# A change to a kernel

A Trainium2 kernel in raw Bass. Each change is traced through the code before it is run; then its result is given, and at the end why.

## The inputs

From the reference program:

~~~python
D_MODEL = 1024
BATCH = 1
SEQ = 256
DEPTH = 2
N_MIXERS = 4
EPS = 1e-6
Q_BLOCK = 128
CHUNK = 128
MLA_HEADS = 8
MLA_NOPE = 128
MLA_ROPE = 64
MLA_V = 128
MLA_Q_LORA = 384
MLA_KV_LORA = 256
ROPE_THETA = 10000.0
DIFF_HEADS = 8
DIFF_HD = D_MODEL // (2 * DIFF_HEADS)
MLSTM_HEADS = 8
MLSTM_QK = D_MODEL // 2 // MLSTM_HEADS
MLSTM_V = D_MODEL // MLSTM_HEADS
RET_HEADS = D_MODEL // 256
RET_QK = 256
RET_V = 2 * D_MODEL // RET_HEADS
FFN_HIDDEN = 2816
CONV_W = 3
DEPTH_2 = 1
HEAD_DIM = 64
MOBA_HEADS = 8
MOBA_BLOCK = 256
MOBA_TOPK = 3
DSA_HEADS = 8
DSA_MAX_TOPK = 256
IDX_HEADS = 8
IDX_DIM = 64
N_GROUPS = 4
EXPERTS_PER_GROUP = 8
N_EXPERTS = N_GROUPS * EXPERTS_PER_GROUP
EXPERT_TOPK = 2
EXPERT_FF = 512
DISPATCH_BLOCK = 256
Q_CHUNK = 128
RMS_EPS = 1e-6
NEG = -1e30
MOBA_WIDTH = MOBA_HEADS * HEAD_DIM
DSA_WIDTH = DSA_HEADS * HEAD_DIM
IDX_SCALE = (IDX_HEADS * IDX_DIM) ** -0.5
IN_COLS = sum(IN_SIZES)
SPLIT_POINTS = tuple(int(v) for v in np.cumsum(IN_SIZES)[:-1])
def setup_inputs(seed=0):
    out = dict(first_inputs(seed))
    for name, value in second_inputs(seed + 1).items():
        if name != "x":
            out[name + "_2"] = value
    return out
def setup_inputs(seed=0):
    import zlib
    import numpy as np
    out = dict(_drawn_inputs(seed))
    spreads = {}
    factors = {'ffn_conv_b': 3.262,
     'diff_subln_g': 3.859,
     'g_mix_2': 4.96,
     'g_ffn_2': 4.033,
     'b_group_2': 8.0,
     'b_expert_2': 8.0,
     'g_final_2': 2.836}
    for name, (base, spread) in spreads.items():
        noise = np.random.default_rng([zlib.crc32(name.encode()), seed]).standard_normal(out[name].shape)
        drawn = base * np.exp(spread * noise) if base else spread * noise
        out[name] = __import__('jax').numpy.asarray(drawn.astype(out[name].dtype))
    for name, factor in factors.items():
        out[name] = (out[name] * factor).astype(out[name].dtype)
    return out
~~~

## The kernel

This version passes the check below. Parts that the changes do not touch are left out, as marked.

~~~python
from contextlib import ExitStack
import numpy as np
import concourse.bass as bass
from concourse import mybir
F32 = mybir.dt.float32
F32R = mybir.dt.float32r
I32 = mybir.dt.int32
ALU = mybir.AluOpType
ACT = mybir.ActivationFunctionType
AX = mybir.AxisListType.X
P = 128
S = 256
NT = S // P
D = 1024
KT = D // P
EPS = 1e-6
NEG = -1e30
QL, KVL = 384, 256
MH, MN, MR = 8, 128, 64
MLA_SCALE = float(MN + MR) ** -0.5
DH = 8
HD = 64
HD_SCALE = float(HD) ** -0.5
F = 2816
FT = F // P
FM = FT // 2
LAM_INIT = 0.8 - 0.6 * float(np.exp(-0.3))
TOPK = min(256, S // 4)
IDX_SCALE = float(8 * 64) ** -0.5
NE, EF = 32, 512
NG, EPG = 4, 8
CAP = 64
ROUNDS = S // CAP
NP = NE // 2
PIECE = 2048
RING = 6
PARTS = 3
SLOT = 4096
SLOTS = 6
C_ID, C_TRI, C_ONE, C_IOTA = 0, 128, 256, 384
C_DIST = 448
C_CAUS = C_DIST + NT * S
C_COS = C_CAUS + NT * S
C_SIN = C_COS + NT * HD
C_END = C_SIN + NT * HD
def constants():
# ... lines 47 to 54 left out
    for t in range(NT):
# ... lines 56 to 59 left out
        c[:, C_COS + t * HD:C_COS + (t + 1) * HD] = np.tile(np.cos(ang), 2)
# ... lines 61 to 63 left out
STAGES = {"mla_att": (MH, 1, 0), "diff_att": (DH, 2, 4), "moba_att": (8, 1, 4), "dsa_att": (8, 1, 4)}
# ... lines 65 to 109 left out
def build(nc, A, cst, out):
    G, W = plan()
    ctx = ExitStack()
    with ctx:
        def sb(name, shape, dt=F32):
            return ctx.enter_context(nc.sbuf_tensor(name, shape, dt))
        def sem(name):
            return ctx.enter_context(nc.semaphore(name))
        bank = [ctx.enter_context(nc.psum_tensor(f"bank{b}", [P, 512], F32)) for b in range(8)]
        with nc.sbuf_tensor("raw", [P, RING, PIECE], F32) as raw, \
                nc.sbuf_tensor("high", [P, PARTS, PIECE], F32R) as high, \
                nc.sbuf_tensor("low", [P, PARTS, PIECE], F32R) as low:
            pass
        ring = sb("ring", [P, SLOTS, SLOT])
        cs = sb("cs", [P, C_END])
        prow = sb("prow", [P, 5, P])
        subT = sb("subT", [P, 1])
        convT = sb("convT", [P, 2, 4, 2, FT])
        gpre, gpost = sb("gpre", [P, D]), sb("gpost", [P, D])
        wr = sb("wr", [P, KT, NG + NE])
        br = sb("br", [P, NG + NE])
        lamp = sb("lamp", [P, 4, HD])
        h = sb("h", [P, NT, D])
        xn = sb("xn", [P, NT, D])
        xh, xl = sb("xh", [P, KT, S], F32R), sb("xl", [P, KT, S], F32R)
        hh, hl = sb("hh", [P, 4, S], F32R), sb("hl", [P, 4, S], F32R)
        st = sb("st", [P, 64])
        att = sb("att", [P, 4, 2, 2, 2])
        room = sb("room", [P, 11648])
        def view(at, n):
            return room[:, at:at + n]
        def r3(ap, **k):
            return ap.rearrange("p (a b) -> p a b", **k)
        qT, kT = r3(view(0, 2048), b=S), r3(view(2048, 2048), b=S)
        vtok = r3(view(4096, 2048), b=D)
        otok = r3(view(6144, 2048), b=D)
        sc_sb = view(8192, 2048).rearrange("p (c j t k) -> p c j t k", c=2, j=2, t=NT)
        rt = r3(view(8192, 1024), b=512)
        qrT = r3(view(9216, 1024), b=S)
        rr = r3(view(10240, 1024), b=512)
        pT = view(10240, 1024).rearrange("p (c k q) -> p c k q", c=2, k=NT)
        krT = view(11264, 256)
        scratch = view(11520, 128)
        pr_sb = xn[:, :, :].rearrange("p a (b c) -> p (a b) c", c=NT * S)
        def prob(hd, j, maps, t, k0=0, n=S):
            return pr_sb[:, (maps * hd + j) % 4, t * S + k0:t * S + k0 + n]
# ... lines 156 to 162 left out
        relu = r3(view(6144, 1024), b=NT * S)
        score = sb("score", [P, NT, S])
        selm = r3(prow[:, 0:4, :].rearrange("p a b -> p (a b)"), b=S)
        work = [score[:, :, :], selm]
# ... lines 167 to 181 left out
        xT = r3(view(8192, 2048), b=S)
        flag = sb("flag", [P, 1], I32)
        wi, top8 = sb("wi", [P, NT, 8]), sb("top8", [P, NT, 8])
        ss_o, rs_o = sb("ss_o", [P, 16]), sb("rs_o", [P, 16])
        w8 = rb[:, 0:8]
        r_top = [rb[:, 8 + 2 * n:10 + 2 * n] for n in range(5)]
# ... lines 188 to 190 left out
        r_sel = r3(rb[:, 112:128], b=EPG)
        r_prod = rb[:, 128:192].rearrange("p (t g e) -> p t g e", t=NT, g=NG)
        bank_full = [sem(f"bank_full{b}") for b in range(8)]
        bank_moved = [sem(f"bank_moved{b}") for b in range(8)]
        arrived = [[sem(f"arrived{c}_{a}") for a in range(2)] for c in range(SLOTS)]
        halves_used = sem("halves_used")
        piece_here = [sem(f"piece_here{b}") for b in range(RING)]
        high_ready, low_ready, pieces_used = sem("high_ready"), sem("low_ready"), sem("pieces_used")
        x_high = sem("x_high")
        gpre_here, gpost_here = sem("gpre_here"), sem("gpost_here")
        s_const, s_tables, s_rows, s_x, s_gains, s_mla = (
            sem(n) for n in ("s_const", "s_tables", "s_rows", "s_x", "s_gains", "s_mla"))
        vec = sem("vec")
        h_ready, h_squares = sem("h_ready"), sem("h_squares")
        xn_ready = sem("xn_ready")
        down_squares, down_ready = sem("down_squares"), sem("down_ready")
        roped = sem("roped")
        post_squares = sem("post_squares")
        neg_max, exped, probs = sem("neg_max"), sem("exped"), sem("probs")
        o_ready, scored, mixed_ready = sem("o_ready"), sem("scored"), sem("mixed_ready")
        lam_dots, lam_exps = sem("lam_dots"), sem("lam_exps")
        up_full, centre, conv_done = sem("up_full"), sem("centre"), sem("conv_done")
        conv_step, g_squared, g_inner, tanhed, g_half, hid_high, hid_ready = (
            sem(n) for n in ("conv_step", "g_squared", "g_inner", "tanhed", "g_half", "hid_high", "hid_ready"))
        params_set, ffn_full = sem("params_set"), sem("ffn_full")
        logits_max, logits_exp, mask_ready, flag_ready = (
            sem(n) for n in ("logits_max", "logits_exp", "mask_ready", "flag_ready"))
        sel_ready, selg_ready, xg_full, xg_ready, h1_full, h3_full, silu_ready, hidden_ready = (
            sem(n) for n in ("sel_ready", "selg_ready", "xg_full", "xg_ready", "h1_full", "h3_full",
                             "silu_ready", "hidden_ready"))
        hidT_full, hidT_ready, sgT_full, sgT_ready, y_full, y_ready, pos_step, moe_full = (
            sem(n) for n in ("hidT_full", "hidT_ready", "sgT_full", "sgT_ready", "y_full", "y_ready",
                             "pos_step", "moe_full"))
        zeros_ready = sem("zeros_ready")
        out_ready, stored = sem("out_ready"), sem("stored")
        def full(eng, g):
            eng.wait_ge(bank_full[g % 8], g // 8 + 1)
        def moved(eng, g):
            eng.wait_ge(bank_moved[g % 8], g // 8 + 1)
        def slot(c, k, n):
            return ring[:, c, 0:k * n].rearrange("p (k n) -> p k n", k=k)
        def parts(p, k, n):
            return [x[:, p % PARTS, 0:k * n].rearrange("p (k n) -> p k n", k=k) for x in (high, low)]
# ... lines 234 to 241 left out
        WIDTH = [PIECE] * W["end"]
# ... lines 243 to 245 left out
        TILES = [(t, 0) for t in range(NT)]
        TILE_HALVES = [(t, q) for t in range(NT) for q in range(2)]
        HALVES = [(t, q) for q in range(2) for t in range(NT)]
        block = ctx.enter_context(nc.Block())
        @block.sync
        def _(sp):
            def load(p, moves, turn=0):
                if p >= RING:
                    sp.wait_ge(low_ready, p - RING + 1 + RING * turn)
                for dst, src in moves:
                    sp.dma_start(dst, src).then_inc(piece_here[p % RING], 16)
            def weights(p, w, pieces):
                w = w.rearrange("(k p) n -> p k n", p=P)
                for k0, k, c0, n in pieces:
# ... lines 260 to 263 left out
                    p += 1
            def rows_on(dst, src):
                sp.dma_start(dst, src.rearrange("(r m) -> r m", m=P)).then_inc(s_rows, 16)
            def pre_gains(n, src):
                if n:
# ... lines 269 to 300 left out
            def square(p, w):
                weights(p, w, [(k, 2, 0, D) for k in range(0, w.shape[0] // P, 2)])
# ... lines 303 to 310 left out
            def ffn(l, behind):
                b = W[f"ffn{l}"]
                ffn_up(b, l, 0)
                ffn_up(b + 1, l, 1)
                for m in range(1, 3):
                    ffn_up(b + 3 * m - 1, l, 2 * m)
                    ffn_up(b + 3 * m, l, 2 * m + 1)
                    ffn_down(b + 3 * m + 1, l, m - 1)
                behind()
                with sp.Fori(0, 4) as i:
                    for s in range(2):
                        ffn_up(b + 8 + 3 * s, l, 4 * i + (6 + 2 * s), i)
                        ffn_up(b + 9 + 3 * s, l, 4 * i + (7 + 2 * s), i)
                        ffn_down(b + 10 + 3 * s, l, 2 * i + (2 + s), i)
                ffn_down(b + 32, l, 10)
# ... lines 326 to 404 left out
        def _(pe):
# ... lines 406 to 414 left out
            def end(ins, g):
                ins.then_inc(bank_full[g % 8], 1)
# ... lines 417 to 420 left out
            def transposes(g, blocks):
# ... lines 422 to 429 left out
                end(ins, g)
            def x_transposed(name, site):
                for q in range(2):
                    for t in range(NT):
                        pe.wait_ge(xn_ready, 4 * site + 2 * q + t + 1)
                        transposes(G[name] + 2 * q + t, [xn[:, t, P * k:P * k + P] for k in range(4 * q, 4 * q + 4)])
                for t in range(NT):
                    moved(pe, G[name] + t)
                late.extend([G[name] + 2, G[name] + 3])
# ... lines 439 to 441 left out
            WAIT = 44
# ... lines 443 to 480 left out
            def square_out(name, p0, x):
                by_token(G[name], p0, x, [2] * (x[0].shape[1] // 2), [512, 512], order=lambda c, t: 2 * t + c)
            def attention(name, q_of, k_of, values, by_tokens, ready, between=None):
                heads, maps, _ = STAGES[name]
                sc, tr, ou, _ = attention_groups(name, G[name])
                for g in ready:
                    moved(pe, g)
                for s in range(heads + 3):
                    if s < heads:
                        for j in range(maps):
                            b = begin(sc[s, j])
                            for t in range(NT):
                                qs, ks = q_of(s, j), k_of(s, j)
                                for n in range(len(qs)):
                                    ins = pe.matmul(b[:, t * S:t * S + S], qs[n][:, t * P:t * P + P], ks[n],
                                                    start=n == 0, stop=n == len(qs) - 1)
                                    if t == 0:
                                        behind(ins)
                            end(ins, sc[s, j])
                    if s == 1 and between:
                        between()
                    if 2 <= s < heads + 2:
                        hd = s - 2
                        pe.wait_ge(probs, att_done[0] + hd + 1)
                        b = begin(tr[hd])
                        for k in range(NT):
                            for t in range(NT):
                                ins = pe.transpose(b[:, k * S + t * P:k * S + t * P + P],
                                                   prob(hd, 0, maps, t, k * P, P), ident)
                        end(ins, tr[hd])
                    if s >= 3:
                        hd = s - 3
                        moved(pe, tr[hd])
                        b = begin(ou[hd])
                        if by_tokens:
                            for t in range(NT):
                                for k in range(NT):
                                    ins = pe.matmul(b[:, t * P:t * P + P], pT[:, hd % 2, k, t * P:t * P + P],
                                                    values(hd, k), start=k == 0, stop=k == NT - 1)
                        else:
                            v = [values(hd, k) for k in range(NT)]
                            m = v[0].shape[1]
                            at = 64 * (hd % 2) if m == 64 else 0
                            for k in range(NT):
                                ins = pe.matmul(b[at:at + m, 0:S], v[k], pT[:, hd % 2, k, :],
                                                start=k == 0, stop=k == NT - 1)
                        end(ins, ou[hd])
                att_done[0] += heads
# ... lines 529 to 532 left out
            X = (xh, xl)
# ... lines 534 to 591 left out
            def ffn(l):
                b = W[f"ffn{l}"]
                n0 = l * FT
                def up(p, j, turn=0):
                    pe.wait_ge(low_ready, p + 1 + RING * turn)
                    w = [y[:, p % PARTS, :].rearrange("p (k a n) -> p k a n", a=2, n=P) for y in (high, low)]
                    for a in range(2):
                        for k in range(KT):
                            k_tile(k)
                            first, ins = product(bank[j % 4][:, a * S:a * S + S], [y[:, k, a, :] for y in w],
                                                 [y[:, k, :] for y in X], k == 0, k == KT - 1)
                            behind(first)
                    ins.then_inc(up_full, 1)
                    owed[0] += 1
                def down(p, j, n, turn=0, start=False, stop=False):
                    pe.wait_ge(low_ready, p + 1 + RING * turn)
                    w = parts(p, 2, D)
                    for x in range(2):
                        pe.wait_ge(hid_ready, n + (n0 + 1 + x))
                        for t in range(NT):
                            for hf in range(2):
                                first, ins = product(bank[4 + 2 * t + hf][:, :],
                                                     [y[:, (j + x) % 4, t * P:t * P + P] for y in (hh, hl)],
                                                     [y[:, x, 512 * hf:512 * hf + 512] for y in w],
                                                     start and x == 0, stop and x == 1)
                                behind(first)
                                if stop and x == 1:
                                    ins.then_inc(ffn_full, 1)
                    owed[0] += 1
                up(b, 0)
                up(b + 1, 1)
                for m in range(1, 3):
                    up(b + 3 * m - 1, 2 * m)
                    up(b + 3 * m, 2 * m + 1)
                    down(b + 3 * m + 1, 2 * m - 2, 2 * m - 2, start=m == 1)
                with pe.Fori(0, 4) as i:
                    for s in range(2):
                        up(b + 8 + 3 * s, 6 + 2 * s, i)
                        up(b + 9 + 3 * s, 7 + 2 * s, i)
                        down(b + 10 + 3 * s, 4 + 2 * s, 4 * i + (4 + 2 * s), i)
                down(b + 32, FT - 2, FT - 2, stop=True)
# ... lines 633 to 697 left out
            def halves(ap):
                return lambda s, j: [ap[64 * (s % 2):64 * (s % 2) + 64, s // 2, :]]
            def gates(a):
                for n in range(2):
                    by_token(G["g" + a] + 2 * n, W["g" + a] + 2 * n, X, [4, 4], [512])
# ... lines 703 to 832 left out
        def _(act):
# ... lines 834 to 838 left out
                act.activation(high[:, p % PARTS, 0:n], raw[:, p % RING, 0:n], ACT.Copy).then_inc(high_ready, 1)
            def split(last):
                while ready[0] <= min(last, W["end"] - 1):
                    high_of(ready[0], WIDTH[ready[0]])
                    ready[0] += 1
            def squares(dst, src, junk, done):
                act.activation(junk, src, ACT.Square, accum_out=dst).then_inc(done, 1)
            def h_sums(site):
                for t in range(NT):
                    if site == 0:
                        act.wait_ge(s_x, 32)
                    else:
                        act.wait_ge(h_ready, 2 * (site - 1) + t + 1)
                    squares(st[:, t:t + 1], h[:, t, :], xn[:, t, :], h_squares)
            def copy(g, dst, src, func=ACT.Copy):
                full(act, g)
                act.activation(dst, src, func).then_inc(bank_moved[g % 8], 1)
            def high_part(g, dst, src, scale=1.0):
                full(act, g)
                act.activation(dst, src, ACT.Copy, scale=scale).then_inc(x_high, 1)
            def high_tiles(name, order, n, first=0, scale=1.0):
                for x, (t, q) in enumerate(order):
                    g = G[name] + x
                    high_part(g, xh[:, first + n * q:first + n * q + n, t * P:t * P + P],
                              bank[g % 8][:, 0:n * P].rearrange("p (a b) -> p a b", b=P), scale)
            def tiles(g, dst, t, n):
                copy(g, dst[:, 0:n, t * P:t * P + P], bank[g % 8][:, 0:n * P].rearrange("p (a b) -> p a b", b=P))
            def out_sums(banks):
                for n, (b, wait) in enumerate(banks):
                    wait(act)
                    squares(st[:, 2 + n:3 + n], bank[b][:, :], view(6400 + 512 * n, 512), post_squares)
            def group_banks(g0):
                return [((g0 + n) % 8, lambda e, g=g0 + n: full(e, g)) for n in range(4)]
            def ffn_banks(l):
                return [(4 + n, lambda e, n=n: e.wait_ge(ffn_full, 4 * l + n + 1)) for n in range(4)]
            heads_done = [0]
            def attention(name, scale, biased, output, between=None):
                heads, maps, _ = STAGES[name]
                sc, tr, ou, _ = attention_groups(name, G[name])
                for s in range(heads + 3):
                    c = s % 2
                    if s < heads:
                        act.wait_ge(neg_max, heads_done[0] + s + 1)
                        if maps == 2 and s >= 2:
                            full(act, tr[s - 2])
                        for j in range(maps):
                            for t in range(NT):
                                src = sc_sb[:, c, j, t, :] if biased else bank[sc[s, 0] % 8][:, t * S:t * S + S]
                                ins = act.activation(prob(s, j, maps, t), src, ACT.Exp,
                                                     bias=att[:, 1, c, j, t:t + 1], scale=scale,
                                                     accum_out=att[:, 2, c, j, t:t + 1])
                                if biased:
                                    ins.then_inc(exped, 1)
                                elif t == NT - 1:
                                    ins.then_inc(bank_moved[sc[s, 0] % 8], 1)
                    if s == 1 and between:
                        between()
                    if 2 <= s < heads + 2:
                        g = tr[s - 2]
                        copy(g, pT[:, s % 2].rearrange("p k q -> p (k q)"), bank[g % 8][:, :])
                    if s >= 3:
                        output(ou[s - 3], s - 3, bank[ou[s - 3] % 8])
                heads_done[0] += heads
            h_sums(0)
            split(1)
            high_tiles("x0", HALVES, 4)
            split(W["dkv"] + 1)
            for t in range(NT):
                full(act, G["mla_down"] + t)
                squares(st[:, 6 + t:7 + t], bank[(G["mla_down"] + t) % 8][:, 0:QL], view(6144 + QL * t, QL), down_squares)
            split(W["uq"] + 1)
            for t in range(NT):
                full(act, G["mla_down"] + 2 + t)
                squares(st[:, 8 + t:9 + t], bank[(G["mla_down"] + 2 + t) % 8][:, 0:KVL],
                        view(6144 + 2 * QL + KVL * t, KVL), down_squares)
            high_tiles("mla_t", TILES, 3)
            high_tiles("mla_t2", TILES, 2, first=3)
            for x in range(4):
                split(W["uq"] + x + 2)
                g = G["mla_qn"] + x
                copy(g, view(512 * x, 512), bank[g % 8][:, :])
            for n in range(2):
                split(W["ukv"] + n + 2)
                for x in range(2):
                    g = G["mla_kv"] + 4 * n + x
                    copy(g, view(2048 + 512 * (2 * n + x), 512), bank[g % 8][:, :])
                for t in range(NT):
                    g = G["mla_kv"] + 4 * n + 2 + t
                    copy(g, vtok[:, t, 512 * n:512 * n + 512], bank[g % 8][:, :])
            for t in range(NT):
                tiles(G["mla_qrt"] + t, qrT, t, 4)
            split(W["ukv"] + 4)
            attention("mla_att", MLA_SCALE, False, lambda g, hd, b: high_part(g, xh[:, hd, :], b[:, 0:S]))
            split(W["mla_wo"] + 5)
            out_sums(group_banks(G["mla_o"]))
            def tile(n, b, par):
                act.wait_ge(up_full, 1 + n)
                for a in range(2):
                    act.activation(fbuf[b][a], bank[b][:, a * S:a * S + S], ACT.Identity,
                                   bias=par(3, a), scale=par(1, a)).then_inc(centre, 1)
                act.wait_ge(conv_done, 1 + n)
                act.activation(fbuf[b][2], fbuf[b][0], ACT.Square, scale=0.044715 ** 0.5).then_inc(g_squared, 1)
                act.wait_ge(g_inner, 1 + n)
                act.activation(fbuf[b][5], fbuf[b][3], ACT.Tanh, scale=(2 / np.pi) ** 0.5).then_inc(tanhed, 1)
            def ffn(l):
                b = W[f"ffn{l}"]
                n0 = l * FT
                for m in range(3):
                    for x in range(2):
                        j = 2 * m + x
                        split(b + 3 * m + 2 + x)
                        tile(n0 + j, j % 4, lambda w, a: convT[:, l, w, a, j:j + 1])
                    split(b + 3 * m + 4)
                with act.Fori(0, 4) as i:
                    for s in range(2):
                        for x in range(2):
                            high_of(b + 11 + 3 * s + x, turn=i)
                            if s == 0 and x == 0:
                                act.wait_ge(params_set, i + (4 * l + 1))
                            j = 2 * s + x
                            tile(4 * i + (n0 + 6 + j), (6 + j) % 4, lambda w, a: cpar[:, w, a, j:j + 1])
                        high_of(b + 13 + 3 * s, turn=i)
                ready[0] = b + 3 * FM + 2
            h_sums(1)
            high_tiles("x1", HALVES, 4)
            ffn(0)
            out_sums(ffn_banks(0))
            h_sums(2)
            high_tiles("x2", HALVES, 4)
            act.wait_ge(lam_dots, 1)
            act.activation(st[:, 12:14], st[:, 10:12], ACT.Exp).then_inc(lam_exps, 1)
            for x in range(8):
                split(min(W["qk"] + x + 3, W["v"] + 1))
                g = G["diff_q"] + x
                copy(g, view(512 * x, 512), bank[g % 8][:, :])
            split(W["v"] + 2)
            def diff_values():
                for hf in range(2):
                    split(W["v"] + 2 * hf + 3)
                    for t in range(NT):
                        g = G["diff_v"] + 2 * hf + t
                        copy(g, vtok[:, t, 512 * hf:512 * hf + 512], bank[g % 8][:, :])
                split(W["v"] + 6)
            def head_out(g, hd, b):
                full(act, g)
                for t in range(NT):
                    act.activation(xl[:, hd, t * P:t * P + P], b[:, t * P:t * P + P], ACT.Square,
                                   accum_out=ss_o[:, 8 * t + hd:8 * t + hd + 1])
                copy(g, otok[:, :, P * hd:P * hd + P], b[:, 0:S].rearrange("p (t d) -> p t d", t=NT))
            attention("diff_att", HD_SCALE, True, head_out, diff_values)
            act.wait_ge(o_ready, 1)
            high_tiles("diff_t", TILE_HALVES, 4, scale=st[:, 15:16])
            split(W["diff_wo"] + 5)
            out_sums(group_banks(G["diff_o"]))
            h_sums(3)
            high_tiles("x3", HALVES, 4)
            ffn(1)
            out_sums(ffn_banks(1))
            h_sums(4)
            high_tiles("x4", HALVES, 4)
            split(W["ki"] + 2)
            for t in range(NT):
                tiles(G["qi_t"] + t, qiT, t, 4)
            split(W["qa"] + 3)
            for t in range(NT):
                g = G["ki_t"] + t
                copy(g, kiT[:, t * P:t * P + P], bank[g % 8][:, 0:P])
            split(W["qa"] + 4)
            for hd in range(8):
                if hd >= 2:
                    act.wait_ge(scored, hd - 1)
                g = G["index"] + hd
                full(act, g)
                act.activation(relu[:, hd % 2, :], bank[g % 8][:, :], ACT.Relu).then_inc(bank_moved[g % 8], 1)
            for name, behind, dst in [("qa", "ka", qaT), ("va", "va", va), ("ka", "va", kaT),
                                      ("qb", "kb", qbT), ("vb", "vb", vb), ("kb", "vb", kbT)]:
                split(W[behind] + 3)
                for t in range(NT):
                    if name[0] == "v":
                        g = G[name] + t
                        copy(g, dst[:, t, :], bank[g % 8][:, :])
                    else:
                        tiles(G[name + "_t"] + t, dst, t, 4)
            def gates(a, sig):
                for n in range(2):
                    split(W["g" + a] + 2 * n + 3)
                    for t in range(NT):
                        g = G["g" + a] + 2 * n + t
                        copy(g, sig[:, t, 512 * n:512 * n + 512], bank[g % 8][:, :], ACT.Sigmoid)
                split(W["g" + a] + 6)
            def half_heads(o):
                def one(g, hd, b):
                    at = 64 * (hd % 2)
                    high_part(g, o[at:at + 64, hd // 2, :], b[at:at + 64, 0:S])
                return one
            split(W["ga"] + 2)
            attention("moba_att", HD_SCALE, True, half_heads(hh), lambda: gates("a", siga))
            gates("b", sigb)
            attention("dsa_att", HD_SCALE, True, half_heads(xh), lambda: split(W["pb"] + 2))
            split(W["pb"] + 3)
            high_tiles("mix_t", TILE_HALVES, 4)
            split(W["end"])
            h_sums(5)
            for t in range(NT):
                tiles(G["x5"] + t, xT, t, 4)
            act.activation(hh[:, 0:2, :], cs[:, 0:2 * S].rearrange("p (a b) -> p a b", b=S), ACT.Copy,
                           scale=0.0).then_inc(zeros_ready, 1)
            for n in range(2):
                act.wait_ge(logits_max, n + 1)
                act.activation(r_exp[n], r_dif[n], ACT.Exp).then_inc(logits_exp, 1)
            def pair(n):
                act.wait_ge(h1_full, 1 + n)
                act.activation(silu, bank[0][:, :], ACT.Silu).then_inc(silu_ready, 1)
                act.wait_ge(hidT_full, 1 + n)
                act.activation(hidT.rearrange("p a b -> p (a b)"), bank[0][:, :], ACT.Copy).then_inc(hidT_ready, 1)
                for hf in range(2):
                    act.wait_ge(y_full, 2 * n + (1 + hf))
                    act.activation(ysb[:, 512 * hf:512 * hf + 512], bank[1 + hf][:, :], ACT.Copy).then_inc(y_ready, 1)
            with act.Fori(0, NP) as i:
                pair(i)
# ... lines 1059 to 1065 left out
        def _(dve):
            steps = [0]
            def link(ins):
                steps[0] += 1
                ins.then_inc(vec, 1)
                dve.wait_ge(vec, steps[0])
            def rsqrt(dst, src, n, scale):
                v, a = st[:, 32:32 + n], st[:, 48:48 + n]
                if n == 2:
                    v2 = st[:, 34:36]
                    dve.tensor_scalar(v2, src, -0.5 * scale, -0.5 * EPS, ALU.mult, ALU.add)
                link(dve.tensor_scalar(v, src, scale, EPS, ALU.mult, ALU.add))
                link(dve.tensor_scalar(a.bitcast(I32), v.bitcast(I32), 1, None, ALU.arith_shift_right))
                link(dve.tensor_scalar(dst.bitcast(I32), a.bitcast(I32), -1, 0x5f3759df, ALU.mult, ALU.add))
                for _ in range(3):
                    if n == 2:
                        for c in range(2):
                            y = dst[:, c:c + 1]
                            ins = dve.scalar_tensor_tensor(a[:, c:c + 1], y, y, v2[:, c:c + 1], ALU.mult, ALU.mult)
                        link(ins)
                    else:
                        link(dve.tensor_tensor(a, dst, dst, ALU.mult))
                        link(dve.scalar_tensor_tensor(a, a, -0.5, v, ALU.mult, ALU.mult))
                    link(dve.scalar_tensor_tensor(dst, a, 1.5, dst, ALU.add, ALU.mult))
            def spread(ap, *shape):
                return ap.unsqueeze(len(ap.shape)).to_broadcast([P, *shape])
            def blocks(ap, n):
                return ap[:, 0:n * P].rearrange("p (a b) -> p a b", b=P)
            x_parts = [0]
            def low_part(g, low_, high_, src, scale=None):
                x_parts[0] += 1
                dve.wait_ge(x_high, x_parts[0])
                if scale is None:
                    ins = dve.tensor_tensor(low_, src, high_, ALU.subtract)
                else:
                    ins = dve.scalar_tensor_tensor(low_, src, scale, high_, ALU.mult, ALU.subtract)
                ins.then_inc(bank_moved[g % 8], 1)
            def low_tiles(name, order, n, first=0, scale=None):
                for i, (t, q) in enumerate(order):
                    g = G[name] + i
                    x = [y[:, first + n * q:first + n * q + n, t * P:t * P + P] for y in (xl, xh)]
                    low_part(g, x[0], x[1], blocks(bank[g % 8], n), scale)
            def normed(site):
                dve.wait_ge(h_squares, 2 * site + 2)
                rsqrt(st[:, 16:18], st[:, 0:2], 2, 1.0 / D)
                dve.wait_ge(gpre_here, 16 * (site + 1))
                for t, q in HALVES:
                    x = slice(512 * q, 512 * q + 512)
                    dve.scalar_tensor_tensor(xn[:, t, x], h[:, t, x], st[:, 16 + t:17 + t], gpre[:, x],
                                             ALU.mult, ALU.mult).then_inc(xn_ready, 1)
            def x_transposed(name, site):
                normed(site)
                low_tiles(name, HALVES, 4)
            def post(site, banks, ring_groups):
                dve.wait_ge(gpost_here, 16 * (site + 1))
                for n, b in enumerate(banks):
                    t, hf = divmod(n, 2)
                    dve.wait_ge(post_squares, 4 * site + n + 1)
                    ins = dve.tensor_tensor(xn[:, t, 512 * hf:512 * hf + 512], bank[b][:, :],
                                            gpost[:, 512 * hf:512 * hf + 512], ALU.mult)
                    ins.then_inc(bank_moved[b] if ring_groups else vec, 1)
                if not ring_groups:
                    steps[0] += 4
                sums = st[:, 2:6].rearrange("p (t h) -> p t h", h=2)
                link(dve.tensor_tensor(st[:, 18:20], sums[:, :, 0], sums[:, :, 1], ALU.add))
                rsqrt(st[:, 16:18], st[:, 18:20], 2, 1.0 / D)
                for g in ring_groups or []:
                    moved(dve, g)
                for t in range(NT):
                    dve.scalar_tensor_tensor(h[:, t, :], xn[:, t, :], st[:, 16 + t:17 + t], h[:, t, :],
                                             ALU.mult, ALU.add).then_inc(h_ready, 1)
            rotations = {}
            def rope(g, t, nh, dst=None, done=roped, off=0):
                if rotations:
                    last = rotations["last"]
                    dve.wait_ge(last, rotations[last.name])
                rotations[done.name] = rotations.get(done.name, 0) + 1
                rotations["last"] = done
                src = bank[g % 8][:, off:off + nh * HD].rearrange("p (h two d) -> p h two d", two=2, d=32)
                t1 = rt[:, 0, 0:nh * HD].rearrange("p (h d) -> p h d", d=HD)
# ... lines 1146 to 1152 left out
                moved(dve, g)
                if dst is None:
                    dve.tensor_tensor(rr[:, t, 0:nh * HD], rt[:, 0, 0:nh * HD], rt[:, 1, 0:nh * HD],
                                      ALU.add).then_inc(roped, 1)
                else:
                    a, b = (rt[:, y, 0:HD].unsqueeze(1).to_broadcast([P, 2, HD]) for y in range(2))
                    dve.tensor_tensor(dst, a, b, ALU.add).then_inc(done, 1)
            exps_done = [0]
            def attention(name, scale, bias=None, output=None, between=None):
                heads, maps, _ = STAGES[name]
                sc, tr, ou, _ = attention_groups(name, G[name])
                for s in range(heads + 4):
                    if s < heads:
                        c = s % 2
                        for j in range(maps):
                            g = sc[s, j]
                            full(dve, g)
                            src = bank[g % 8][:, :].rearrange("p (t k) -> p t k", t=NT)
                            if bias:
                                ap, factor = bias(s)
                                dve.scalar_tensor_tensor(sc_sb[:, c, j], ap, factor, src, ALU.mult,
                                                         ALU.add).then_inc(bank_moved[g % 8], 1)
                                moved(dve, g)
                                src = sc_sb[:, c, j]
                            link(dve.tensor_reduce(att[:, 0, c, j, :], src, AX, ALU.max))
                        dve.tensor_scalar(att[:, 1, c, 0:maps, :], att[:, 0, c, 0:maps, :], -scale, None,
                                          ALU.mult).then_inc(neg_max, 1)
                    if s >= 4 and output:
                        output(ou[s - 4], s - 4, bank[ou[s - 4] % 8])
                    if 1 <= s <= heads:
                        hd, c = s - 1, (s - 1) % 2
                        if bias:
                            exps_done[0] += NT * maps
                            dve.wait_ge(exped, exps_done[0])
                        else:
                            moved(dve, sc[hd, 0])
                        link(dve.reciprocal(att[:, 3, c, 0:maps, :], att[:, 2, c, 0:maps, :]))
                        if maps == 2:
                            link(dve.tensor_scalar(att[:, 3, c, 1, :], att[:, 3, c, 1, :], st[:, 14:15], None, ALU.mult))
                            for t in range(NT):
                                p1 = prob(hd, 1, maps, t)
                                ins = dve.tensor_scalar(p1, p1, att[:, 3, c, 1, t:t + 1], None, ALU.mult)
                            link(ins)
                        for t in range(NT):
                            p0, r0 = prob(hd, 0, maps, t), att[:, 3, c, 0, t:t + 1]
                            if maps == 2:
                                ins = dve.scalar_tensor_tensor(p0, p0, r0, prob(hd, 1, maps, t), ALU.mult, ALU.add)
                            else:
                                ins = dve.tensor_scalar(p0, p0, r0, None, ALU.mult)
                        ins.then_inc(probs, 1)
                    if s == 1 and between:
                        between()
            x_transposed("x0", 0)
            dve.wait_ge(s_tables, 16)
            g = G["mla_down"]
            dve.wait_ge(down_squares, 2)
            rsqrt(st[:, 20:22], st[:, 6:8], 2, 1.0 / QL)
            dve.wait_ge(s_mla, 32)
            for t in range(NT):
                dve.scalar_tensor_tensor(cqn[:, t, :], bank[(g + t) % 8][:, 0:QL], st[:, 20 + t:21 + t],
                                         gpost[:, 0:QL], ALU.mult, ALU.mult).then_inc(bank_moved[(g + t) % 8], 1)
            dve.wait_ge(down_squares, 4)
            rsqrt(st[:, 22:24], st[:, 8:10], 2, 1.0 / KVL)
            for t in range(NT):
                dve.scalar_tensor_tensor(ckvn[:, t, :], bank[(g + 2 + t) % 8][:, 0:KVL], st[:, 22 + t:23 + t],
                                         gpost[:, QL:QL + KVL], ALU.mult, ALU.mult)
                rope(g + 2 + t, t, 1, krr[:, t, :].rearrange("p (a b) -> p a b", a=2), down_ready, off=KVL)
# ... lines 1220 to 1242 left out
            def tile(n, b, par):
                x, u = [fbuf[b][a] for a in range(2)], [bank[b][:, a * S:a * S + S] for a in range(2)]
                dve.wait_ge(centre, 2 * n + 2)
                for a in range(2):
                    ins = dve.scalar_tensor_tensor(x[a][:, 1:S], u[a][:, 0:S - 1], par(0, a), x[a][:, 1:S],
                                                   ALU.mult, ALU.add)
                ins.then_inc(conv_step, 1)
                dve.wait_ge(conv_step, n + 1)
                for a in range(2):
                    ins = dve.scalar_tensor_tensor(x[a][:, 0:S - 1], u[a][:, 1:S], par(2, a), x[a][:, 0:S - 1],
                                                   ALU.mult, ALU.add)
                ins.then_inc(conv_done, 1)
                dve.wait_ge(g_squared, n + 1)
                dve.scalar_tensor_tensor(fbuf[b][3], fbuf[b][2], 1.0, x[0], ALU.add, ALU.mult).then_inc(g_inner, 1)
                dve.wait_ge(tanhed, n + 1)
                dve.scalar_tensor_tensor(fbuf[b][2], fbuf[b][5], 1.0, x[0], ALU.add, ALU.mult).then_inc(g_half, 1)
                dve.wait_ge(g_half, n + 1)
                dve.scalar_tensor_tensor(fbuf[b][4], fbuf[b][2], 0.5, x[1], ALU.mult, ALU.mult)
                dve.scalar_tensor_tensor(hh[:, b, :], fbuf[b][2], 0.5, x[1], ALU.mult, ALU.mult).then_inc(hid_high, 1)
                dve.wait_ge(hid_high, n + 1)
                dve.tensor_tensor(hl[:, b, :], fbuf[b][4], hh[:, b, :], ALU.subtract).then_inc(hid_ready, 1)
            def ffn(l):
                for j in range(6):
                    tile(l * FT + j, j % 4, lambda w, a: convT[:, l, w, a, j:j + 1])
                with dve.Fori(0, 4) as i:
                    dve.tensor_copy(cpar[:, :, :, :], convT[:, l, :, :, bass.ds(4 * i + 6, 4)]).then_inc(params_set, 1)
                    dve.wait_ge(params_set, i + (4 * l + 1))
                    for x in range(4):
                        tile(4 * i + (l * FT + 6 + x), (6 + x) % 4, lambda w, a: cpar[:, w, a, x:x + 1])
# ... lines 1272 to 1278 left out
            link(dve.tensor_tensor(lp, lv[:, :, 0, :], lv[:, :, 1, :], ALU.mult))
            dve.tensor_reduce(st[:, 10:12], lp, AX, ALU.add).then_inc(lam_dots, 1)
            dve.wait_ge(lam_exps, 1)
            link(dve.tensor_tensor(st[:, 14:15], st[:, 12:13], st[:, 13:14], ALU.subtract))
            link(dve.tensor_scalar(st[:, 14:15], st[:, 14:15], LAM_INIT, -1.0, ALU.add, ALU.mult))
            link(dve.tensor_scalar(st[:, 15:16], subT[:, :], 1.0 - LAM_INIT, None, ALU.mult))
            attention("diff_att", HD_SCALE, lambda s: (dist, -(2.0 ** -(s + 1.0)) / HD_SCALE))
            for g in attention_groups("diff_att", G["diff_att"])[2].values():
                moved(dve, g)
            rsqrt(rs_o[:, 0:16], ss_o[:, 0:16], 16, 1.0 / P)
            for t in range(NT):
                o3 = otok[:, t].rearrange("p (h d) -> p h d", d=P)
                dve.tensor_tensor(o3, o3, spread(rs_o[:, 8 * t:8 * t + 8], 8, P), ALU.mult).then_inc(o_ready, 1)
            low_tiles("diff_t", TILE_HALVES, 4, scale=st[:, 15:16])
            post(2, [(G["diff_o"] + n) % 8 for n in range(4)], range(G["diff_o"], G["diff_o"] + 4))
            x_transposed("x3", 3)
# ... lines 1295 to 1326 left out
            def output(low_, high_):
                def one(g, hd, b):
                    at = 64 * (hd % 2)
                    low_part(g, low_[at:at + 64, hd // 2, :], high_[at:at + 64, hd // 2, :], b[at:at + 64, 0:S])
                return one
# ... lines 1332 to 1365 left out
            for t in range(NT):
# ... lines 1367 to 1371 left out
                moved(dve, G["hyb_o"] + 2 * t + 1)
                dve.tensor_copy(st[:, 24:25], h[:, t, 0:1]).then_inc(h_ready, 1)
            normed(5)
            for t in range(NT):
# ... lines 1376 to 1383 left out
            link(dve.tensor_scalar(w8, cs[:, C_IOTA:C_IOTA + 8], -1.0, 8.0, ALU.mult, ALU.add))
            def minus_max(dst, src, top, n):
                link(dve.tensor_reduce(top, src, AX, ALU.max))
                return dve.tensor_tensor(dst, src, spread(top, NT, n), ALU.subtract)
            def first_max(hot, dif, top, n):
                w = w8[:, 0:n].unsqueeze(1).to_broadcast([P, NT, n])
# ... lines 1390 to 1417 left out
            link(dve.tensor_tensor(r_hot[1], r_hot[1], r_hot[2], ALU.add))
            for dst, src in [(gate, r_sel), (mask, r_hot[1])]:
                for t in range(NT):
                    ins = dve.tensor_tensor(dst[:, t].rearrange("p (g e) -> p g e", g=NG),
                                            r_hot[0][:, t, :].unsqueeze(2).to_broadcast([P, NG, EPG]),
                                            src[:, t, :].unsqueeze(1).to_broadcast([P, NG, EPG]), ALU.mult)
# ... lines 1424 to 1429 left out
            link(dve.tensor_scalar(posm, posm, -1.0, None, ALU.add))
            dve.tensor_reduce(st[:, 25:26], bank[g % 8][:, 2 * NE:3 * NE], AX, ALU.max).then_inc(bank_moved[g % 8], 1)
            moved(dve, g)
            dve.tensor_scalar(flag[:, :], st[:, 25:26], CAP + 0.5, None, ALU.is_gt).then_inc(flag_ready, 1)
            iota = cs[:, C_IOTA:C_IOTA + CAP].unsqueeze(1).to_broadcast([P, 2, CAP])
            def of_pair(ap, t, i):
                return ap[:, t, bass.ds(2 * i, 2)].unsqueeze(2).to_broadcast([P, 2, CAP])
# ... lines 1437 to 1465 left out
            one_round(0)
            over = dve.value_load(flag[0:1, 0:1], min_val=0, max_val=1)
            with dve.If(over):
                with dve.Fori(1, ROUNDS) as r:
                    dve.tensor_scalar(posm, posm, -float(CAP), None, ALU.add).then_inc(pos_step, 1)
                    dve.wait_ge(pos_step, r)
                    one_round(r * NP)
            for t in range(NT):
                for hf in range(2):
                    dve.wait_ge(moe_full, 2 * t + hf + 1)
                    x = h[:, t, 512 * hf:512 * hf + 512]
                    ins = dve.tensor_tensor(x, x, bank[4 + 2 * t + hf][:, :], ALU.add)
                ins.then_inc(h_ready, 1)
            dve.wait_ge(h_squares, 14)
            rsqrt(st[:, 16:18], st[:, 0:2], 2, 1.0 / D)
            dve.wait_ge(gpost_here, 5 * 16)
            for t in range(NT):
                dve.scalar_tensor_tensor(xn[:, t, :], h[:, t, :], st[:, 16 + t:17 + t], gpost[:, :],
                                         ALU.mult, ALU.mult).then_inc(out_ready, 1)
_INS = ["x", "norm_g", "ffn_w_up", "ffn_conv_w", "ffn_conv_b", "ffn_w_down", "mla_w_dq", "mla_q_norm_g", "mla_w_uq",
        "mla_w_dkv", "mla_kv_norm_g", "mla_w_ukv", "mla_w_o", "diff_w_qkv", "diff_lambda", "diff_subln_g", "diff_w_o",
        "g_mix_2", "w_in_2", "w_proj_a_2", "w_proj_b_2", "w_out_2", "g_ffn_2", "w_group_2", "b_group_2", "w_expert_2",
        "b_expert_2", "w1_2", "w3_2", "w2_2", "g_final_2"]
def kernel(**inputs):
    import concourse.bacc as _bacc
    from concourse.bass_utils import run_bass_kernel_spmd as _run
    nc = _bacc.Bacc("TRN2", target_bir_lowering=False, num_devices=1)
    arrays, aps = {}, {}
    for name in _INS:
        a = np.ascontiguousarray(inputs[name])
        arrays[f"in_{name}"] = a
        aps[name] = nc.dram_tensor(f"in_{name}", a.shape, mybir.dt.from_np(a.dtype), kind="ExternalInput").ap()
    arrays["constants"] = constants()
    cst = nc.dram_tensor("constants", (P, C_END), F32, kind="ExternalInput").ap()
    out = nc.dram_tensor("out", (1, S, D), F32, kind="ExternalOutput").ap()
# ... lines 1501 to 1504 left out
~~~

## The check

Each version is built for the chip and then run in the instruction-level simulator with its race detector on. The run must end, and the outputs must be finite and agree with the reference within bounds. A version can fail by a data race, a semaphore race, a deadlock, NaN or inf, wrong values, a read of memory that it has not written, or a refusal by the build. The simulator fills memory that was never written with NaN and refuses most reads of bytes that still belong to an earlier tile.

## Change 1, to the kernel above

~~~diff
--- before.py
+++ after.py
@@ -134,6 +134,7 @@
         xh, xl = sb("xh", [P, KT, S], F32R), sb("xl", [P, KT, S], F32R)
         hh, hl = sb("hh", [P, 4, S], F32R), sb("hl", [P, 4, S], F32R)
         st = sb("st", [P, 64])
+        eps_t = sb("eps_t", [P, 8])
         att = sb("att", [P, 4, 2, 2, 2])
         room = sb("room", [P, 11648])
         def view(at, n):
@@ -202,6 +203,7 @@
             sem(n) for n in ("s_const", "s_tables", "s_rows", "s_x", "s_gains", "s_mla"))
         vec = sem("vec")
         h_ready, h_squares = sem("h_ready"), sem("h_squares")
+        eps_set, sums_ready, guessed = sem("eps_set"), sem("sums_ready"), sem("guessed")
         xn_ready = sem("xn_ready")
         down_squares, down_ready = sem("down_squares"), sem("down_ready")
         roped = sem("roped")
@@ -850,6 +852,13 @@
                     else:
                         act.wait_ge(h_ready, 2 * (site - 1) + t + 1)
                     squares(st[:, t:t + 1], h[:, t, :], xn[:, t, :], h_squares)
+                act.wait_ge(h_squares, 2 * site + 2)
+                guess(st[:, 0:2])
+            def guess(sums):
+                act.activation(st[:, 16:18], sums, ACT.Abs_reciprocal_sqrt, bias=eps_t[:, 0:1],
+                               scale=1.0 / D).then_inc(guessed, 1)
+            def load_table(func, col):
+                act.activation(eps_t[:, col:col + 1], eps_t[:, 0:1], func)
             def copy(g, dst, src, func=ACT.Copy):
                 full(act, g)
                 act.activation(dst, src, func).then_inc(bank_moved[g % 8], 1)
@@ -866,7 +875,12 @@
             def out_sums(banks):
                 for n, (b, wait) in enumerate(banks):
                     wait(act)
+                    if n == 0:
+                        outs_done[0] += 1
                     squares(st[:, 2 + n:3 + n], bank[b][:, :], view(6400 + 512 * n, 512), post_squares)
+                act.wait_ge(sums_ready, outs_done[0])
+                guess(st[:, 18:20])
+            outs_done = [0]
             def group_banks(g0):
                 return [((g0 + n) % 8, lambda e, g=g0 + n: full(e, g)) for n in range(4)]
             def ffn_banks(l):
@@ -899,6 +913,8 @@
                     if s >= 3:
                         output(ou[s - 3], s - 3, bank[ou[s - 3] % 8])
                 heads_done[0] += heads
+            act.wait_ge(eps_set, 1)
+            load_table(ACT.Abs_reciprocal_sqrt, 1)
             h_sums(0)
             split(1)
             high_tiles("x0", HALVES, 4)
@@ -929,6 +945,7 @@
                 tiles(G["mla_qrt"] + t, qrT, t, 4)
             split(W["ukv"] + 4)
             attention("mla_att", MLA_SCALE, False, lambda g, hd, b: high_part(g, xh[:, hd, :], b[:, 0:S]))
+            load_table(ACT.Abs_reciprocal_sqrt, 2)
             split(W["mla_wo"] + 5)
             out_sums(group_banks(G["mla_o"]))
             def tile(n, b, par):
@@ -962,6 +979,7 @@
             h_sums(1)
             high_tiles("x1", HALVES, 4)
             ffn(0)
+            load_table(ACT.Abs_reciprocal_sqrt, 3)
             out_sums(ffn_banks(0))
             h_sums(2)
             high_tiles("x2", HALVES, 4)
@@ -986,6 +1004,7 @@
                                    accum_out=ss_o[:, 8 * t + hd:8 * t + hd + 1])
                 copy(g, otok[:, :, P * hd:P * hd + P], b[:, 0:S].rearrange("p (t d) -> p t d", t=NT))
             attention("diff_att", HD_SCALE, True, head_out, diff_values)
+            load_table(ACT.Abs_reciprocal_sqrt, 4)
             act.wait_ge(o_ready, 1)
             high_tiles("diff_t", TILE_HALVES, 4, scale=st[:, 15:16])
             split(W["diff_wo"] + 5)
@@ -993,6 +1012,7 @@
             h_sums(3)
             high_tiles("x3", HALVES, 4)
             ffn(1)
+            load_table(ACT.Abs_reciprocal_sqrt, 5)
             out_sums(ffn_banks(1))
             h_sums(4)
             high_tiles("x4", HALVES, 4)
@@ -1035,12 +1055,14 @@
             attention("moba_att", HD_SCALE, True, half_heads(hh), lambda: gates("a", siga))
             gates("b", sigb)
             attention("dsa_att", HD_SCALE, True, half_heads(xh), lambda: split(W["pb"] + 2))
+            load_table(ACT.Abs_reciprocal_sqrt, 6)
             split(W["pb"] + 3)
             high_tiles("mix_t", TILE_HALVES, 4)
             split(W["end"])
             h_sums(5)
             for t in range(NT):
                 tiles(G["x5"] + t, xT, t, 4)
+            load_table(ACT.Exp, 7)
             act.activation(hh[:, 0:2, :], cs[:, 0:2 * S].rearrange("p (a b) -> p a b", b=S), ACT.Copy,
                            scale=0.0).then_inc(zeros_ready, 1)
             for n in range(2):
@@ -1087,6 +1109,15 @@
                         link(dve.tensor_tensor(a, dst, dst, ALU.mult))
                         link(dve.scalar_tensor_tensor(a, a, -0.5, v, ALU.mult, ALU.mult))
                     link(dve.scalar_tensor_tensor(dst, a, 1.5, dst, ALU.add, ALU.mult))
+            def refined(dst, src):
+                v2, a = st[:, 34:36], st[:, 48:50]
+                dve.tensor_scalar(v2, src, -0.5 / D, -0.5 * EPS, ALU.mult, ALU.add)
+                guesses[0] += 1
+                dve.wait_ge(guessed, guesses[0])
+                link(dve.tensor_tensor(a, dst, dst, ALU.mult))
+                link(dve.tensor_tensor(a, a, v2, ALU.mult))
+                link(dve.scalar_tensor_tensor(dst, a, 1.5, dst, ALU.add, ALU.mult))
+            guesses = [0]
             def spread(ap, *shape):
                 return ap.unsqueeze(len(ap.shape)).to_broadcast([P, *shape])
             def blocks(ap, n):
@@ -1107,7 +1138,7 @@
                     low_part(g, x[0], x[1], blocks(bank[g % 8], n), scale)
             def normed(site):
                 dve.wait_ge(h_squares, 2 * site + 2)
-                rsqrt(st[:, 16:18], st[:, 0:2], 2, 1.0 / D)
+                refined(st[:, 16:18], st[:, 0:2])
                 dve.wait_ge(gpre_here, 16 * (site + 1))
                 for t, q in HALVES:
                     x = slice(512 * q, 512 * q + 512)
@@ -1127,8 +1158,9 @@
                 if not ring_groups:
                     steps[0] += 4
                 sums = st[:, 2:6].rearrange("p (t h) -> p t h", h=2)
-                link(dve.tensor_tensor(st[:, 18:20], sums[:, :, 0], sums[:, :, 1], ALU.add))
-                rsqrt(st[:, 16:18], st[:, 18:20], 2, 1.0 / D)
+                dve.tensor_tensor(st[:, 18:20], sums[:, :, 0], sums[:, :, 1], ALU.add).then_inc(sums_ready, 1)
+                dve.wait_ge(sums_ready, site + 1)
+                refined(st[:, 16:18], st[:, 18:20])
                 for g in ring_groups or []:
                     moved(dve, g)
                 for t in range(NT):
@@ -1202,6 +1234,7 @@
                         ins.then_inc(probs, 1)
                     if s == 1 and between:
                         between()
+            dve.memset(eps_t[:, 0:1], EPS).then_inc(eps_set, 1)
             x_transposed("x0", 0)
             dve.wait_ge(s_tables, 16)
             g = G["mla_down"]
@@ -1477,7 +1510,7 @@
                     ins = dve.tensor_tensor(x, x, bank[4 + 2 * t + hf][:, :], ALU.add)
                 ins.then_inc(h_ready, 1)
             dve.wait_ge(h_squares, 14)
-            rsqrt(st[:, 16:18], st[:, 0:2], 2, 1.0 / D)
+            refined(st[:, 16:18], st[:, 0:2])
             dve.wait_ge(gpost_here, 5 * 16)
             for t in range(NT):
                 dve.scalar_tensor_tensor(xn[:, t, :], h[:, t, :], st[:, 16 + t:17 + t], gpost[:, :],
~~~

### Trace

**Step 1. The hunks in order.**
- `eps_t = sb("eps_t", [P, 8])`: a new SBUF tensor, 32 bytes per partition.
- `eps_set, sums_ready, guessed`: three new semaphores.
- ScalarE `h_sums`: adds `act.wait_ge(h_squares, 2 * site + 2)` and `guess(st[:, 0:2])`. `guess` writes `st[:, 16:18]` and increments `guessed`. `load_table` writes one column of `eps_t`.
- ScalarE `out_sums`: counts `outs_done`, waits on `sums_ready`, then calls `guess(st[:, 18:20])`.
- ScalarE start: waits `eps_set` and loads a table into column 1. Later loads use columns 2 to 7, the last with Exp.
- VectorE `refined`: one Newton step through `st[:, 34:36]` and `st[:, 48:50]`.
- `normed`, `post` and the tail: `rsqrt` becomes `refined`. In `post` the sum increments `sums_ready` instead of `vec`.
- VectorE start: a memset of `eps_t[:, 0:1]` increments `eps_set`.

**Step 2. Space and semaphores.** Printed tensors in bytes per partition: ring 98304 (raw 49152 + high 24576 + low 24576 = 98304, the same bytes), cs 6912, prow 2560, subT 4, convT 1408, gains 8192, wr 1152, br 144, lamp 1024, h and xn 16384, xh and xl 16384, hh and hl 8192, st 256, att 128, room 46592, score 2048, flag/wi/top8 132, ss_o/rs_o 128. The sum is 209944. The Trainium skill's SBUF page puts about 208 KiB in reach, so about 2,800 bytes remain. Lines 167-181 and 188-190 are left out and may hold more tensors. The growth is 32 bytes. The printed semaphores number roughly 95 against the 256 on the core, of which some are reserved, so three more should fit.

**Step 3. Is `eps_t` written before it is read?** The VectorE stream begins with `dve.memset(eps_t[:, 0:1], EPS).then_inc(eps_set, 1)`. ScalarE does `act.wait_ge(eps_set, 1)` before its first `load_table`. Columns 1 to 7 are each written once, by ScalarE, and nobody reads them. Column 0 is never written again. The bias is a [P, 1] SBUF operand and the scale an immediate, both legal for ACTIVATE.

**Step 4. Are the sums there before each guess?** Site 0: two squares bring `h_squares` to 2, and ScalarE waits for 2 before reading `st[:, 0:2]`. Site 3 waits 8 and site 5 waits 12. The engine waits on its own completion, so the accumulator outputs are not read stale. VectorE waits for the same values in `normed`.

For `post(0)`: `post_squares` reaches 4, VectorE adds into `st[:, 18:20]` and sets `sums_ready` to 1. ScalarE's `outs_done` is 1 and waits for 1; VectorE waits `site + 1` = 1. The four `out_sums` calls (mla_o, ffn0, diff_o, ffn1) give 1, 2, 3, 4, matching sites 0 to 3.

**Step 5. Can a guess overwrite `st[:, 16:18]` while VectorE still reads it?** The last readers before a later guess are the `xn` writes in `normed` and the `h` updates in `post`.
- Guess of `h_sums(1)`: both earlier waits, `h_ready` 1 and 2, come from the two `h` updates of `post(0)`, so those reads are complete. Sites 2 to 4 wait up to 4, 6, 8 in the same manner.
- Site 5 waits 9 and 10, from the `tensor_copy` into `st[:, 24:25]`, long after `normed(4)` whose `xn` tiles fed the transposes.
- Guess of `out_sums`: it follows `sums_ready`, issued after `normed(site)` on VectorE, and follows full product banks that depend on `xn_ready`.

The overwrite of VectorE's own earlier result by ScalarE is ordered by the same waits. No printed instruction uses columns 16:18 in between; the left-out VectorE lines cannot be checked.

**Step 6. Does `guessed` pair off?** ScalarE order: h0, o0, h1, o1, h2, o2, h3, o3, h4, h5, giving 10. VectorE order: `normed(0)`, `post(0)`, through `post(3)`, `normed(4)`, `normed(5)`, also 10, then the tail `refined` wants 11. Lines 1059 to 1065 of ScalarE are left out. The tail's `dve.wait_ge(h_squares, 14)` needs two more squares, and `h_sums(6)` would wait `h_ready` 11 and 12, exactly what the loop over `moe_full` supplies. A call to `h_sums(6)` would give guess 11. That call is not printed; the counts are consistent with it, and direct squares would instead leave VectorE waiting.

**Step 7. Can the new ScalarE waits close a cycle?** In `out_sums` ScalarE now waits for VectorE's sum, which needs `gpost_here`, `post_squares` and nothing later from ScalarE. SP's gain load could stand behind a piece load needing later splits. However, after `out_sums` the next ScalarE act was already `h_sums(site)`, waiting on `h_ready`, which itself needs the same `post`. No split stood between them in any of the four places. `moved(dve, g)` for ring groups is met by `post`'s own increments. No cycle appears.

**Step 8. VectorE read-after-write with fewer links.** `v2` is written without a link. It is followed by `link(dve.tensor_tensor(a, dst, dst, ...))`, whose completion is waited for before `link(dve.tensor_tensor(a, a, v2, ...))` reads `v2`; VectorE's queue is strict FIFO and a full instruction stands between. `st[:, 18:20]` is read for `v2` only after `dve.wait_ge(sums_ready, site + 1)`. The final write of `dst` is linked before use.

With `ring_groups` empty, four `vec` increments and `steps[0] += 4` remain. The sum no longer adds to `vec` and is no longer counted, so the first link waits for exactly four plus one. That link also covers the `xn` writes. All increments of `vec` come from VectorE.

**Step 9. Is the arithmetic right?** The guess is 1/sqrt(sum/1024 + 1e-6). `v2` = -0.5·(sum/D + EPS). `a` = y²·v2, and (a + 1.5)·y is the Newton step. A relative error e becomes about 1.5e². The Trainium skill warns that Rsqrt has accuracy issues and gives sqrt a loose budget of 65536 ULP; it does not give one for Abs_reciprocal_sqrt. Even an error of 0.8 percent would become about 1e-4, scaling a whole token alike. Expert selection with biases is the sensitive place, but a realistic fit error lies far lower after the step.

`rsqrt` stays for other widths: the 2-wide calls with `QL`, `KVL` and the 16-wide call are untouched.

**Step 10. Table loads and names.** The skill says the back end puts a load before activations needing another set, so `load_table` only moves the cost; Copy, Square and Identity are filler functions. `guess` and `outs_done` are defined before the first `h_sums(0)` or `out_sums` call executes, so the closures resolve. Whether the builder accepts the function name cannot be settled from the skill, which flags only Rsqrt and Reciprocal.

**Step 11. Weighing.** No printed line shows a fault. The riskiest access is ScalarE's write to `st[:, 16:18]`, closed by `act.wait_ge(h_ready, 2 * (site - 1) + t + 1)` and `act.wait_ge(sums_ready, outs_done[0])`. Residual risks are the unprinted last ScalarE sums, acceptance of the function and its accuracy. The forecast is a pass.

Verdict before the run: it passes the check (chance of passing: 82 in 100).

### Result

The version passed the check.

## Why change 1 passed

A near version failed with a data race:

~~~text
RaceCondition: Single-core race (core 0)
WRITE(st) without proper synchronization with prior op WRITE(st) which is Activation instruction #316, but this WRITE is only synchronized with Activation instructions through #315.
Prior Instruction I-6558 : ACT Activation out=[dt.float32@st_set+43:[[64, 128], [1, 1]]] in=[dt.float32@st_set+30:[[64, 128], [1, 1]], 0, 1, 0] func=ActivationFunctionType.Abs_reciprocal_sqrt 
[cut]
~~~

From that version to this one (the hunks that bear on the fault; 7 others are left out):

~~~diff
--- before.py
+++ after.py
@@ -135,4 +135,5 @@
         hh, hl = sb("hh", [P, 4, S], F32R), sb("hl", [P, 4, S], F32R)
         st = sb("st", [P, 64])
+        eps_t = sb("eps_t", [P, 8])
         att = sb("att", [P, 4, 2, 2, 2])
         room = sb("room", [P, 11648])
@@ -855,8 +856,8 @@
                 guess(st[:, 0:2])
             def guess(sums):
-                act.activation(st[:, 16:18], sums, ACT.Abs_reciprocal_sqrt, bias=st[:, 30:31],
+                act.activation(st[:, 16:18], sums, ACT.Abs_reciprocal_sqrt, bias=eps_t[:, 0:1],
                                scale=1.0 / D).then_inc(guessed, 1)
             def load_table(func, col):
-                act.activation(st[:, col:col + 1], st[:, 30:31], func)
+                act.activation(eps_t[:, col:col + 1], eps_t[:, 0:1], func)
             def copy(g, dst, src, func=ACT.Copy):
                 full(act, g)
@@ -1004,5 +1005,5 @@
                 copy(g, otok[:, :, P * hd:P * hd + P], b[:, 0:S].rearrange("p (t d) -> p t d", t=NT))
             attention("diff_att", HD_SCALE, True, head_out, diff_values)
-            load_table(ACT.Abs_reciprocal_sqrt, 43)
+            load_table(ACT.Abs_reciprocal_sqrt, 4)
             act.wait_ge(o_ready, 1)
             high_tiles("diff_t", TILE_HALVES, 4, scale=st[:, 15:16])
~~~

The easy break is where `load_table` puts its throwaway result while VectorE uses `st` as scratch. `rsqrt` takes `v, a = st[:, 32:32 + n], st[:, 48:48 + n]`. The call `rsqrt(rs_o[:, 0:16], ss_o[:, 0:16], 16, 1.0 / P)` therefore writes columns 32 to 47.

Before it, VectorE waits with `moved(dve, g)` for the output groups. ScalarE raises those in `head_out`'s `copy`, ahead of the table load after `diff_att`. The load has no increment and VectorE waits for no later ScalarE instruction before `rsqrt`, so nothing orders it before `rsqrt`.

The near version wrote that result with `load_table(ACT.Abs_reciprocal_sqrt, 43)`. The message names the write at `st_set+43`, its input at `st_set+30`, and a second WRITE synchronized only through Activation #315, one short of #316. The printed part does not name the second WRITE; in the printed code the only other write that covers column 43 is the 16-wide first write of `v`.

In this version `act.activation(eps_t[:, col:col + 1], eps_t[:, 0:1], func)` with column 4 shares no bytes with `st`. Column 0 is ordered by `act.wait_ge(eps_set, 1)`.

The deciding rule, two unordered writes to the same bytes, comes from the message; the overlap comes from the code. On a chip (not run) a late write could replace `v` in column 43 and spoil `rs_o` column 11.

The trace in hindsight. The forecast was right. Step 3 decided it: columns 1 to 7 of `eps_t` are written only by `load_table` and read by nobody. The trace did not compare this with `st[:, 32:48]`, the 16-wide `rsqrt` scratch, and step 11 named `st[:, 16:18]` as the riskiest access.

Step 10 goes beyond its source in "Copy, Square and Identity are filler functions": the Trainium skill names copy and identity among the fillers and does not name Square. This touches cost only.

The total of 209944 bytes, the `h_ready` values and the ten printed guesses recount correctly.

Steps 2, 5 and 6 rested partly on left-out lines, steps 9 and 10 on an assumed fit and function name. The pass settles, for the simulator, the eleventh guess, the function's acceptance and the accuracy after one Newton step.

To carry over. When an instruction is added on one engine only for its side effect, compare its output bytes with the widest scratch slice that another engine takes from the same tensor, and check whether the other engine's last wait covers an instruction issued after the signalling one and carrying no increment.
